# A change to a kernel

A Trainium2 kernel in Tile. Each change is traced through the code before it is run; then its result is given, and at the end why.

## The inputs

From the reference program:

~~~python
D_MODEL = 2048
BATCH = 1
SEQ = 256
DEPTH = 2
N_A_LAYERS = DEPTH // 2
N_B_LAYERS = DEPTH - N_A_LAYERS
EPS = 1e-6
SSM_EXPAND = 2
D_INNER = SSM_EXPAND * D_MODEL
SSM_HEAD_DIM = 64
SSM_HEADS = D_INNER // SSM_HEAD_DIM
SSM_GROUPS = 8
SSM_HEADS_PER_GROUP = SSM_HEADS // SSM_GROUPS
D_STATE = 128
CONV_WIDTH = 4
SSD_CHUNK = 128
D_BC = SSM_GROUPS * D_STATE
D_XBC = D_INNER + 2 * D_BC
D_IN_PROJ = D_INNER + D_XBC + SSM_HEADS
ATT_HEAD_DIM = 128
ATT_HEADS = D_MODEL // ATT_HEAD_DIM
D_ATT = ATT_HEADS * ATT_HEAD_DIM
Q_BLOCK = 128
FFN_MULT_OF = 256
D_FF = -(-8 * D_MODEL // (3 * FFN_MULT_OF)) * FFN_MULT_OF
kernel_name = 'yoco_mamba2_fox_hybrid'
_drawn_inputs = setup_inputs
def setup_inputs(seed: int = 0) -> dict:
    key = jax.random.key(seed)
    ks = jax.random.split(key, 24)
    f32 = jnp.float32
    def nrm(k, shape, scale):
        return jax.random.normal(k, shape, f32) * scale
    def gain(k, shape):
        return 1.0 + 0.02 * jax.random.normal(k, shape, f32)
    x = nrm(ks[0], (BATCH, SEQ, D_MODEL), 1.0)
    a_norm_w = gain(ks[1], (N_A_LAYERS, D_MODEL))
    a_in_proj = nrm(ks[2], (N_A_LAYERS, D_MODEL, D_IN_PROJ), D_MODEL ** -0.5)
    a_conv_w = nrm(ks[3], (N_A_LAYERS, CONV_WIDTH, D_XBC), CONV_WIDTH ** -0.5)
    a_conv_b = nrm(ks[4], (N_A_LAYERS, D_XBC), 0.02)
    dt0 = jnp.exp(jax.random.uniform(ks[5], (N_A_LAYERS, SSM_HEADS), f32, math.log(1e-3), math.log(1e-1)))
    a_dt_bias = dt0 + jnp.log(-jnp.expm1(-dt0))
    a_A_log = jnp.log(jax.random.uniform(ks[6], (N_A_LAYERS, SSM_HEADS), f32, 1.0, 16.0))
    a_D = 1.0 + 0.1 * jax.random.normal(ks[7], (N_A_LAYERS, SSM_HEADS), f32)
    a_gnorm_w = gain(ks[8], (N_A_LAYERS, D_INNER))
    a_out_proj = nrm(ks[9], (N_A_LAYERS, D_INNER, D_MODEL), D_INNER ** -0.5)
    kv_norm_w = gain(ks[10], (D_MODEL,))
    w_kvf = nrm(ks[11], (D_MODEL, 2 * D_ATT + ATT_HEADS), D_MODEL ** -0.5)
    b_f = jax.random.uniform(ks[12], (ATT_HEADS,), f32, 1.0, 4.0)
    k_norm_w = gain(ks[13], (ATT_HEAD_DIM,))
    b_norm_w = gain(ks[14], (N_B_LAYERS, D_MODEL))
    w_q = nrm(ks[15], (N_B_LAYERS, D_MODEL, D_ATT), D_MODEL ** -0.5)
    q_norm_w = gain(ks[16], (N_B_LAYERS, ATT_HEAD_DIM))
    w_o = nrm(ks[17], (N_B_LAYERS, D_ATT, D_MODEL), D_ATT ** -0.5)
    ffn_norm_w = gain(ks[18], (DEPTH, D_MODEL))
    w_gate_up = nrm(ks[19], (DEPTH, D_MODEL, 2 * D_FF), D_MODEL ** -0.5)
    w_down = nrm(ks[20], (DEPTH, D_FF, D_MODEL), D_FF ** -0.5)
    return {'x': x, 'a_norm_w': a_norm_w, 'a_in_proj': a_in_proj, 'a_conv_w': a_conv_w,
            'a_conv_b': a_conv_b, 'a_dt_bias': a_dt_bias, 'a_A_log': a_A_log, 'a_D': a_D,
            'a_gnorm_w': a_gnorm_w, 'a_out_proj': a_out_proj, 'kv_norm_w': kv_norm_w,
            'w_kvf': w_kvf, 'b_f': b_f, 'k_norm_w': k_norm_w, 'b_norm_w': b_norm_w,
            'w_q': w_q, 'q_norm_w': q_norm_w, 'w_o': w_o, 'ffn_norm_w': ffn_norm_w,
            'w_gate_up': w_gate_up, 'w_down': w_down}
def setup_inputs(seed=0):
    import zlib
    import numpy as np
    out = dict(_drawn_inputs(seed))
    spreads = {}
    factors = {'a_gnorm_w': 3.396,
     'kv_norm_w': 8.0,
     'k_norm_w': 8.0,
     'b_norm_w': 8.0,
     'q_norm_w': 8.0,
     'ffn_norm_w': 3.52}
    for name, (base, spread) in spreads.items():
        noise = np.random.default_rng([zlib.crc32(name.encode()), seed]).standard_normal(out[name].shape)
        drawn = base * np.exp(spread * noise) if base else spread * noise
        out[name] = jnp.asarray(drawn.astype(out[name].dtype))
    for name, factor in factors.items():
        out[name] = (out[name] * factor).astype(out[name].dtype)
    return out
~~~

## The kernel

This version passes the check below. Parts that the changes do not touch are left out, as marked.

~~~python
from collections import deque
from contextlib import ExitStack
import concourse.bass as bass
import concourse.tile as tile
from concourse import mybir
from concourse.masks import make_identity, make_upper_triangular
from concourse._compat import with_exitstack
F32 = mybir.dt.float32
F32R = mybir.dt.float32r
AF = mybir.ActivationFunctionType
ALU = mybir.AluOpType
AX = mybir.AxisListType
PSUM = bass.MemoryType.PSUM
DRAM = bass.MemoryType.DRAM
P = 128
T = 256
NT = T // P
DM = 2048
KD = DM // P
NB = 512
DI = 4096
G = 8
NH = 64
HPG = NH // G
HD = 64
DFF = 5632
NFB = DFF // NB
AH = 16
EPS = 1e-6
SCALE = 128.0 ** -0.5
BIG = 1e30
KT = 4
WOUT, DN0, DN1 = (4, 6), (3, 7), (3, 6, 9)
WARM = 9
RAW = 6
SPL = 4
PACE = (224, 6, 12)
LAT = 0.4
STEP = 1.3
AHEAD = (4.0, 4.0, 4.0)
C_AN, C_F0, C_KV, C_BN, C_F1 = 0, 16, 32, 48, 64
C_GN = 80
C_QW, C_KW = 112, 113
C_CW = 114
NCOLS = C_CW + 48 * 5
R_DTB, R_AL, R_D, R_BF = 0, 64, 128, 192
NROWS = 208
class Do(tuple):
    def __add__(self, other):
        return Do(tuple(self) + tuple(other))
def E(us):
    return Do((("E", us, None),))
def V(us):
    return Do((("V", us, None),))
def A(us, table=None):
    return Do((("A", us, table),))
def Q(us):
    return Do((("Q", us, None),))
EXP, SILU = "exp", "silu"
SYNC = object()
EVAC = object()
class Task:
    def __init__(self, gen, queue, ready=0.0):
        self.gen, self.queue, self.ready = gen, queue, ready
        self.done, self.evac, self.sync, self.on, self.last = False, False, False, None, "E"
class Flow:
    def __init__(self):
        self.urgent, self.mid, self.lazy = deque(), deque(), deque()
        self.at = {"E": 0.0, "A": 0.0, "V": 0.0, "Q": 0.0}
        self.table, self.current = None, None
    def spawn(self, gen, queue=None):
        q = self.urgent if queue is None else queue
        t = Task(gen, q, max(self.at["E"], self.current.ready if self.current else 0.0))
        q.append(t)
        return t
    def work(self, eng, us, ready=0.0, table=None):
        if table is not None and table != self.table:
            self.table = table
            us += 1.3
        self.at[eng] = max(self.at[eng], ready) + us
        return self.at[eng]
# ... lines 82 to 99 left out
    def waits(self, t):
        if t.on is not None and t.on.done:
            t.ready = max(t.ready, t.on.ready)
            t.on = None
        return t.on is not None
    def pump(self):
        for q, ahead in ((self.urgent, AHEAD[0]), (self.mid, AHEAD[1]), (self.lazy, AHEAD[2])):
            while q:
                t = q[0]
                now = self.at["E"]
                if t.done:
                    q.popleft()
                elif self.waits(t) or t.ready > now + (-LAT if t.sync else ahead):
                    break
                elif max(self.at["A"], self.at["V"]) > now + ahead:
                    return
                else:
                    self.advance(t)
    def finish_all(self, lazy=True):
        for q in (self.urgent, self.mid, self.lazy) if lazy else (self.urgent, self.mid):
            while q:
                self.finish(q[-1])
                q.popleft()
    def finish(self, t, evac=False):
        while not (t.evac if evac else t.done):
            first = t.queue[0]
            if first.done:
                t.queue.popleft()
            elif self.waits(first):
                self.finish(first.on)
            else:
                self.advance(first)
class Slot:
    def __init__(self, summed=False):
        self.tile, self.task, self.summed, self.sums, self.adder = None, None, summed, None, None
class Unit:
    def __init__(self, blk, kg, src, width, ks, step=2):
        self.blk, self.kg, self.src, self.width, self.ks = blk, kg, src, width, ks
        self.pieces = [list(range(a, min(a + step, len(ks)))) for a in range(0, len(ks), step)]
        self.raw, self.dead = None, False
class Sum:
    def __init__(self, one, other):
        self.one, self.other, self.tile, self.made = one, other, None, False
class Block:
    def __init__(self, xs, done, fills=None, wcol=None):
        self.xs, self.done, self.fills, self.wcol = xs, done, fills, wcol
        self.units, self.ps, self.task, self.after = [], None, None, None
class Cross:
    def __init__(self, left, right, parts, made):
        self.left, self.right, self.parts, self.made, self.ps = left, right, parts, made, {}
        self.order = "fdcaegb" if made else "dgacebf"
class Group:
    def __init__(self, cross, units, x, first, last):
        self.cross, self.units, self.x, self.first, self.last = cross, units, x, first, last
@with_exitstack
def kernel_body(ctx: ExitStack, tc: tile.TileContext, xT_d, x_d, cols_d, rows_d, wdt_d, win_d,
                     wout_d, gu0_d, dn0_d, wq_d, wk_d, wf_d, wv_d, wo_d, gu1_d, dn1_d, out_d):
    nc = tc.nc
    ctx.enter_context(tc.manual_schedule())
    const = ctx.enter_context(tc.tile_pool(name="const", bufs=1))
    slots = ctx.enter_context(tc.tile_pool(name="slots", bufs=15))
    wraw = ctx.enter_context(tc.tile_pool(name="wraw", bufs=RAW))
    wspl = ctx.enter_context(tc.tile_pool(name="wspl", bufs=SPL))
    work = ctx.enter_context(tc.tile_pool(name="work", bufs=4))
    phase = ctx.enter_context(tc.tile_pool(name="phase", bufs=1))
    small = ctx.enter_context(tc.tile_pool(name="small", bufs=4))
    acc = ctx.enter_context(tc.tile_pool(name="acc", bufs=4, space=PSUM))
    mis = ctx.enter_context(tc.tile_pool(name="mis", bufs=4, space=PSUM))
    dram = ctx.enter_context(tc.tile_pool(name="dram", bufs=1, space=DRAM))
    uid = [0]
    def nm(s):
        uid[0] += 1
        return f"{s}_{uid[0]}"
    def slot(shape, dtype=F32, name="sl"):
        return slots.tile(shape, dtype, tag="slot", name=nm(name))
    def bank(shape):
        return mis.tile(shape, F32, tag="mis", name=nm("mis"))
    def tok(name):
        return work.tile([P, NB], F32, tag="tok", name=nm(name))
    def tiny(width, name):
        return small.tile([P, width], F32, tag=f"{name}{width}", name=nm(name))
    flow = Flow()
    spawn = flow.spawn
    def split_hi(hi, src, scal=None):
        if scal is None:
            nc.scalar.copy(out=hi, in_=src)
        else:
            nc.scalar.activation(hi, src, AF.Copy, scale=scal)
    def split_lo(hi, lo, src, scal=None):
        if scal is None:
            nc.vector.tensor_tensor(out=lo, in0=src, in1=hi.bitcast(F32), op=ALU.subtract)
        else:
            nc.vector.scalar_tensor_tensor(out=lo, in0=src, scalar=scal, in1=hi.bitcast(F32),
                                           op0=ALU.mult, op1=ALU.subtract)
    def split(hi, lo, src, scal=None):
        split_hi(hi, src, scal)
        split_lo(hi, lo, src, scal)
    cols = const.tile([P, NCOLS], F32, name="cols")
    rows = const.tile([P, NROWS], F32, name="rows")
    nc.sync.dma_start(out=cols, in_=cols_d)
    table = const.tile([P, 8], F32, name="table")
    nc.vector.memset(table, 0.0)
    nc.scalar.copy(out=table, in_=table)
    ident = const.tile([P, P], F32, name="ident")
    make_identity(nc, ident)
    triu = const.tile([P, P], F32, name="triu")
    make_upper_triangular(nc, triu)
    ones = const.tile([P, P], F32, name="ones")
    nc.gpsimd.memset(ones, 1.0)
    mhalf = const.tile([P, 4], F32, name="mhalf")
    nc.gpsimd.memset(mhalf, -0.5)
    amask = const.tile([P, 2, P], F32, name="amask")
# ... lines 212 to 214 left out
    h = const.tile([P, NT, DM], F32, name="h")
    def col(i):
        return cols[:, i:i + 1]
    blocks = []
    sums = []
    def halves(b, kg, src, ks):
        w = src.rearrange("p (k n) -> p k n", n=NB)
        return [Unit(b, kg, w[:, 2 * i:2 * i + 2], NB, ks[i]) for i in range(2)]
    def wide(xs, src, done, fills=None, wcol=None):
        b = Block(xs, done, fills, wcol)
        for kg in range(len(xs)):
            b.units += halves(b, kg, src[kg], ([0, 1], [2, 3]))
        blocks.append(b)
    def narrow(xs, src, width, done, wcol=None):
        b = Block(xs, done, None, wcol)
        b.units.append(Unit(b, 0, src, width, list(range(KT * len(xs))), NB // width))
        blocks.append(b)
    def pair(xs, sources, done, fills, crossed, parts, made=False):
        both = [Block(xs, d, f) for d, f in zip(done, fills)]
        x = Cross(*both, parts, made)
        order, rights = [], []
        for kg in range(len(xs)):
            us = [halves(b, kg, src[kg], ([0, 2], [1, 3])) for b, src in zip(both, sources)]
            if kg in crossed:
                if not (made and kg > crossed[0]):
                    order += rights
                    rights = []
                (b11, b21), (b12, b22) = us
                if made:
                    c, a = Sum(b22.src, b12.src), Sum(b22.src, b21.src)
                    sums.extend((c, a))
                    first = {"f": b12, "d": b21, "c": Unit(None, kg, c, NB, [1, 3]),
                             "a": Unit(None, kg, a, NB, [1, 3]), "g": b11}
                else:
                    first = {"d": b21, "g": b11, "+": b22, "f": b12}
                order.append(Group(x, first, xs[kg], kg == crossed[0], kg == crossed[-1]))
            else:
                for b, u in zip(both, us):
                    b.units += u
                order += us[0]
                rights += us[1]
        if made and len(crossed) > 1:
            n = next(i for i in range(len(order) - 1, 0, -1) if isinstance(order[i], Group))
            both[0].after = order.pop(n)
            order.append(both[0].after)
        blocks.append(order + rights)
    def next_sum():
        new = next((v for v in sums if v.tile is None), None)
        old = next((v for v in sums if v.tile is not None and not v.made), None)
        if new is not None:
            new.tile = dram.tile([P, 2, NB], F32, name=nm("wsum"))
            nc.sync.dma_start(out=new.tile, in_=new.one)
        if old is not None:
            nc.gpsimd.dma_start(out=old.tile, in_=old.other, accum_op=ALU.add)
            old.made = True
    def slot_of(s):
        t = None
        while t is not s.task:
            t = s.task
            flow.finish(t)
        return s.tile
    def load(u, apart=False, before=None):
        u.raw = wraw.tile([P, len(u.ks), u.width], F32, tag="wraw", name=nm("wraw"))
        src = u.src
        if isinstance(src, Sum):
            while not src.made:
                next_sum()
            src = src.tile
        for js in u.pieces if apart else [range(len(u.ks))]:
            if before is not None:
                before([u.ks[j] for j in js])
            nc.sync.dma_start(out=u.raw[:, js[0]:js[-1] + 1, :], in_=src[:, js[0]:js[-1] + 1, :])
    def split_piece(u, js):
# ... lines 288 to 291 left out
        wcol = u.blk.wcol
        u.dead = js is u.pieces[-1]
        if u.width < NB:
            both = wspl.tile([P, n, 2, u.width], F32R, tag="whi", name=nm("whi"))
# ... lines 296 to 300 left out
        hi = wspl.tile([P, n, u.width], F32R, tag="whi", name=nm("whi"))
        lo = wspl.tile([P, n, u.width], F32R, tag="wlo", name=nm("wlo"))
        if wcol is None:
            split(hi, lo, raw)
        else:
            for i, j in enumerate(js):
                split(hi[:, i, :], lo[:, i, :], raw[:, i, :], col(wcol + u.kg * KT + u.ks[j]))
        return hi, lo, ready
    def split_cross(group, name):
        us = group.units
        def add(out, in0, in1):
            flow.work("V", 1.22, flow.at["E"])
            nc.vector.tensor_tensor(out=us[out].raw, in0=us[in0].raw, in1=us[in1].raw, op=ALU.add)
        if group.cross.made:
            place, dead = {"e": "c", "b": "c"}, {"f": "f", "c": "d", "a": "a", "g": "g", "b": "c"}
            early, late = {}, {"c": ("c", "c", "d"), "e": ("c", "c", "g")}
        else:
            place, dead = {"a": "d", "c": "+", "e": "d", "b": "+"}, {"c": "g", "e": "d", "b": "+", "f": "f"}
            early = {"g": ("+", "f", "+"), "c": ("d", "f", "d")}
            late = {"d": ("d", "d", "+"), "c": ("+", "g", "d")}
        src = us[place.get(name, name)].raw
        hi = wspl.tile([P, 2, NB], F32R, tag="whi", name=nm("whi"))
        lo = wspl.tile([P, 2, NB], F32R, tag="wlo", name=nm("wlo"))
        split_hi(hi, src)
        if name in early:
            add(*early[name])
        split_lo(hi, lo, src)
        ready = flow.work("V", 1.22, flow.work("A", 1.05, flow.at["E"]) + LAT)
        if name in late:
            add(*late[name])
        if name in dead:
            us[dead[name]].dead = True
        return hi, lo, ready
    def cross_step(group, name, parts):
        hi, lo, ready = parts
        flow.work("E", 0.0, ready)
        x, act = group.cross, group.x
        s = slot_of(act)
        if act.adder is not None:
# ... lines 340 to 345 left out
        ps = x.ps[name]
        def a_of(part, p):
            if name in "dgb":
                k, t = {"d": (1, 0), "g": (0, 0), "b": (0, 1)}[name]
                return s[:, part, 2 * p + k, t * P:(t + 1) * P]
            return act.sums[:, "acef".index(name), part, p, :]
# ... lines 352 to 363 left out
    def finish_block(b):
        b.task = spawn(b.done(b.ps))
        if b.fills is not None:
            b.fills.task = b.task
    def stream(pre_load, pre_split):
        pieces, units = [], []
        for b in blocks:
            for u in b.units if isinstance(b, Block) else b:
                if isinstance(u, Group):
                    pieces += [(u, n) for n in u.cross.order]
                    units += u.units.values()
                else:
                    pieces += [(u, ks) for ks in u.pieces]
                    units.append(u)
        parts = {}
        loaded, dead = [0], [0]
        def load_on():
            while dead[0] < len(units) and units[dead[0]].dead:
                dead[0] += 1
            while loaded[0] < min(dead[0] + RAW, len(units)):
                i = loaded[0]
                if i in pre_load:
                    pre_load[i]()
                pace = PACE[1] if i < PACE[0] else PACE[2]
                if i % pace == pace - 1:
                    next_sum()
                load(units[i], i == 0, load_x0 if i < 2 else None)
                loaded[0] += 1
        def split_to(n):
            for i in range(len(parts), min(n, len(pieces))):
                u, js = pieces[i]
                if i in pre_split:
                    pre_split[i]()
                parts[i] = split_cross(u, js) if isinstance(u, Group) else split_piece(u, js)
                load_on()
        load_on()
        split_to(SPL - 1)
        held = deque()
        for i, (u, ks) in enumerate(pieces):
# ... lines 403 to 422 left out
            if b.ps is None:
# ... lines 424 to 426 left out
                b.ps = [acc.tile([P, u.width], F32, tag="acc", name=nm("acc")) for _ in range(NT)]
# ... lines 428 to 446 left out
    def rsqrt_of(ss, n, width):
        ms = tiny(width, "ms")
        nc.vector.tensor_scalar(out=ms, in0=ss, scalar1=1.0 / n, scalar2=EPS, op0=ALU.mult, op1=ALU.add)
        r = tiny(width, "rs")
        nc.gpsimd.tensor_tensor(out=r, in0=ms, in1=mhalf[:, :width], op=ALU.pow)
        return r
    def sumsq(src, out1):
        nc.scalar.activation(tok("junk"), src, AF.Square, accum_out=out1)
    def to_slot(dst, src, wcol):
        s = dst.tile = slot([P, 2, KT, T], F32R, "xT")
        for half in range(2):
            ps = bank([P, 2, T])
            for f in range(2):
                for t in range(NT):
                    nc.tensor.transpose(ps[:, f, t * P:(t + 1) * P], src(t, 2 * half + f), ident)
            yield E(0.43)
            if wcol is None:
                split(s[:, 0, 2 * half:2 * half + 2, :], s[:, 1, 2 * half:2 * half + 2, :], ps)
                yield A(0.48) + V(0.6)
            else:
                for f in range(2):
                    k = 2 * half + f
                    split_hi(s[:, 0, k, :], ps[:, f, :], col(wcol + k))
                for f in range(2):
                    k = 2 * half + f
                    split_lo(s[:, 0, k, :], s[:, 1, k, :], ps[:, f, :], col(wcol + k))
                yield A(0.72) + V(0.8)
            if dst.summed:
                yield from sums_of(dst, half, ps, wcol)
    def sums_of(dst, half, ps, wcol):
        y = tok("y").rearrange("p (f t) -> p f t", t=T)
        for f in range(2):
            nc.scalar.activation(y[:, f], ps[:, f, :], AF.Copy, scale=col(wcol + 2 * half + f))
        yield A(0.9)
        yield from sums_from(dst, half, y)
    def sums_from(dst, half, y):
        if half == 0:
            dst.sums = slot([P, 4, 2, 2, P], F32R, "xS")
        s = tok("xsum").rearrange("p (n t) -> p n t", t=P)
        sub = ALU.subtract
        nc.vector.tensor_tensor(out=s[:, 0], in0=y[:, 1, P:], in1=y[:, 0, P:], op=sub)
        nc.vector.tensor_tensor(out=s[:, 1], in0=y[:, 1, :P], in1=y[:, 1, P:], op=sub)
        nc.vector.tensor_tensor(out=s[:, 2], in0=y[:, 1, :P], in1=s[:, 0], op=sub)
        nc.vector.tensor_tensor(out=s[:, 3], in0=y[:, 0, :P], in1=s[:, 2], op=sub)
        yield V(0.9)
        split(dst.sums[:, :, 0, half, :], dst.sums[:, :, 1, half, :], s)
        yield A(0.6) + V(0.6)
    def add_sums(dst):
        def run():
            if not dst.task.done:
                yield dst.task
            s = dst.tile
            for half in range(2):
                y = tok("y").rearrange("p (f t) -> p f t", t=T)
                part = [s[:, i, 2 * half:2 * half + 2, :].bitcast(F32) for i in range(2)]
                nc.vector.tensor_tensor(out=y, in0=part[0], in1=part[1], op=ALU.add)
                yield V(0.66)
                yield from sums_from(dst, half, y)
        dst.adder = spawn(run(), flow.lazy)
    def h_slot(dst, j, wcol):
        yield from to_slot(dst, lambda t, f: h[:, t, (4 * j + f) * P:(4 * j + f + 1) * P],
                           None if wcol is None else wcol + 4 * j)
    def softplus(v, n):
        tmp = tok("sp")
        av, u, z, z2 = (tmp[:, i * P:i * P + n] for i in range(4))
        nc.vector.scalar_tensor_tensor(out=av, in0=v, scalar=-1.0, in1=v, op0=ALU.mult, op1=ALU.max)
        nc.scalar.activation(u, av, AF.Exp, scale=-1.0)
        yield V(0.15) + A(0.15, EXP)
        nc.vector.tensor_scalar(out=av, in0=u, scalar1=2.0, scalar2=None, op0=ALU.add)
        nc.vector.reciprocal(out=av, in_=av)
        nc.vector.tensor_tensor(out=z, in0=u, in1=av, op=ALU.mult)
# ... lines 518 to 530 left out
    def of_h(j):
        return [[h[:, t, i * NB:(i + 1) * NB] for t in range(NT)] for i in (j, j + 1)]
    def tt(out, in0, in1, op=ALU.add):
        nc.vector.tensor_tensor(out=out, in0=in0, in1=in1, op=op)
        return V(0.66)
    def parts_to_h(j):
        def run(x):
            m, ((l0, l1), (r0, r1)), sub = x.ps, of_h(j), ALU.subtract
            v, w = tok("d"), tok("w")
            nc.scalar.copy(out=v, in_=m["d"])
            yield A(0.48)
            yield tt(l0, l0, v)
            yield tt(v, m["e"], v, sub)
            yield tt(w, m["a"], v)
            yield tt(v, m["c"], v, sub)
            yield tt(r0, r0, w)
            yield tt(w, w, m["c"], sub)
            yield tt(l1, l1, v)
            yield tt(r1, r1, w)
        return run
    def out_stage(xs, w_d, wcol, crossed, summed=(), later=()):
        ss = const.tile([P, NT, 4], F32, name=nm("ss"))
        nxt = [Slot(j in summed) for j in range(4)]
        r = [None]
        def done(j):
            def run(ps):
                for t in range(NT):
                    hb = h[:, t, j * NB:(j + 1) * NB]
                    yield tt(hb, hb, ps[t])
                yield EVAC
                nxt[j].task = spawn(take(j), flow.mid)
            return run
        def take(j):
            yield SYNC
            yield from h_slot(nxt[j], j, wcol)
            for t in range(NT):
                sumsq(h[:, t, j * NB:(j + 1) * NB], ss[:, t, j:j + 1])
                yield A(0.6)
            if j == 3:
                tot = tiny(NT, "tot")
                nc.vector.tensor_reduce(out=tot, in_=ss, axis=AX.X, op=ALU.add)
                r[0] = rsqrt_of(tot, DM, NT)
                for kg in later:
                    add_sums(nxt[kg])
        for j in (0, 2):
            pair(xs, w_d[j:j + 2], (done(j), done(j + 1)), nxt[j:j + 2], crossed, parts_to_h(j))
        return nxt, r
    def ffn_up(xs, r, gu_d, summed):
        acts = [Slot() for _ in range(NFB)]
        sub = ALU.subtract
        def parts(x):
            m = x.ps
            d, v, y, u = (tok(i) for i in ("d", "v", "y", "u"))
            x.part = d, y, v, u
            nc.scalar.copy(out=d, in_=m["d"])
            yield A(0.48)
            yield tt(v, m["e"], d, sub)
            yield tt(y, m["c"], v, sub)
        def parts_of_up(x):
            m, v, u = x.ps, *x.part[2:]
            yield tt(v, m["a"], v)
            yield tt(u, v, m["c"], sub)
        def gate(x, ps):
            for t, g in enumerate(x.part[:2]):
                yield tt(g, ps[t], g)
            yield EVAC
            yield from parts_of_up(x)
            for t, g in enumerate(x.part[:2]):
                nc.scalar.activation(g, g, AF.Silu, scale=r[0][:, t:t + 1])
                yield A(0.6, SILU)
        def up(x, ps, nb):
            g, s = x.part[:2], x.part[2:]
            for t in range(NT):
                yield tt(s[t], ps[t], s[t])
            yield EVAC
            for t in range(NT):
                nc.vector.scalar_tensor_tensor(out=s[t], in0=s[t], scalar=r[0][:, t:t + 1], in1=g[t], op0=ALU.mult, op1=ALU.mult)
                yield V(0.66)
            yield SYNC
            yield from to_slot(acts[nb], lambda t, f: s[t][:, f * P:(f + 1) * P], None)
            if nb == NFB - 1:
                for kg in summed:
                    add_sums(acts[kg])
        for nb in range(NFB):
            x = [None]
            def took(y, x=x):
                x[0] = y
                if xs[1].adder is not None:
                    flow.finish(xs[1].adder)
                return parts(y)
            pair(xs, gu_d[2 * nb:2 * nb + 2], (lambda ps, x=x: gate(x[0], ps), lambda ps, x=x, nb=nb: up(x[0], ps, nb)),
                 (None, acts[nb]), (1, 2) if 0 < nb < NFB - 1 else (2,), took, made=True)
        return acts
    ssm = phase.tile([P, 8, NH], F32, tag="c2", name="ssm")
    dt, a_t, acum = ssm[:, 0:2, :], ssm[:, 2:4, :], ssm[:, 4:6, :]
    aneg, ea = ssm[:, 6, :], ssm[:, 7, :]
    acT_d = dram.tile([NH, T], F32, name="acT_d")
    rstd = const.tile([P, NT], F32, name="rstd")
    xs1 = [Slot() for _ in range(4)]
    xraw = [None] * 4
    def load_x(kg):
        if kg % 2 == 0:
            xraw[kg] = slot([P, 2, KT, T], F32, "xraw")
            xraw[kg + 1] = xraw[kg]
        if kg > 0:
            nc.sync.dma_start(out=xraw[kg][:, kg % 2], in_=xT_d[:, kg * KT:(kg + 1) * KT, :])
    def load_x0(ks):
        nc.sync.dma_start(out=xraw[0][:, 0, ks[0]:ks[-1] + 1], in_=xT_d[:, ks[0]:ks[-1] + 1, :])
    def split_x(kg):
        def run():
            s = xs1[kg].tile = slot([P, 2, KT, T], F32R, "xT")
            for k in range(KT):
                split(s[:, 0, k, :], s[:, 1, k, :], xraw[kg][:, kg % 2, k, :], col(C_AN + kg * KT + k))
                yield A(0.4) + V(0.4)
        xs1[kg].task = spawn(run())
        return xs1[kg].task
    def stats():
        sq = [slot([P, 2, KT, T], F32, "sq") for _ in range(2)]
        for kg in range(4):
# ... lines 650 to 656 left out
        ps = bank([P, NT, 2])
# ... lines 658 to 665 left out
    def late_loads():
        nc.sync.dma_start(out=rows, in_=rows_d.partition_broadcast(P))
    x_v = x_d.rearrange("(t p) d -> p t d", p=P)
    def dt_done(psT):
        ps = yield from turn(psT, NH)
        for t in range(NT):
            for part, add in ((0, rows[:, R_DTB:R_DTB + NH]), (1, dt[:, t])):
                nc.vector.scalar_tensor_tensor(out=dt[:, t], in0=ps[:, t, part], scalar=rstd[:, t:t + 1],
                                               in1=add, op0=ALU.mult, op1=ALU.add)
        spawn(decay(), flow.mid)
        yield V(0.3)
    def turn(psT, n):
        raw = tok("nar")
        nc.scalar.copy(out=raw[:2 * n, :T], in_=psT)
        yield A(0.3)
        yield EVAC
        yield SYNC
        ps = bank([P, NT, 2, n])
        for t in range(NT):
            nc.tensor.transpose(ps[:, t].rearrange("p a n -> p (a n)"), raw[:2 * n, t * P:(t + 1) * P],
                                ident[:2 * n, :2 * n])
        yield E(0.2)
        return ps
# ... lines 689 to 718 left out
        for half in range(2):
# ... lines 720 to 742 left out
    btok = phase.tile([P, G, P], F32, tag="c4", name="btok")
    def bc_done(i):
        def run(ps):
            if i % 2 == 0:
                bc[i // 2] = slot([P, G, T], F32, "bc")
            dst = bc[i // 2][:, 4 * (i % 2):4 * (i % 2) + 4, :]
            yield stat[0]
            yield from conv_block(ps, 32 + 4 * i, dst)
            if i < 2:
                spawn(to_btok(i, dst), flow.mid)
        return run
    def to_btok(i, dst):
        yield SYNC
        pb = bank([P, 4, P])
        for f in range(4):
            nc.tensor.transpose(pb[:, f, :], dst[:, f, 0:P], ident)
        yield E(0.43)
        nc.scalar.copy(out=btok[:, 4 * i:4 * i + 4, :], in_=pb)
        yield A(0.5)
    xs_pair = [None] * 4
    def xs_of(g):
        return xs_pair[g // 2][:, g % 2]
    ssd_task = [None] * G
    def x_done(g):
        def run(ps):
            if g % 2 == 0:
                xs_pair[g // 2] = slot([P, 2, NT, NB], F32, "xs")
            xf = slot([P, 4, T], F32, "xf")
            yield from conv_block(ps, 4 * g, xf)
            spawn(x_back(g, xf), flow.mid)
        return run
    def x_back(g, xf):
        xg = xs_of(g)
        yield SYNC
        for t in range(NT):
            pt = bank([P, 4, P])
            for f in range(4):
                nc.tensor.transpose(pt[:, f, :], xf[:, f, t * P:(t + 1) * P], ident)
            yield E(0.43)
            nc.scalar.copy(out=xg[:, t], in_=pt.rearrange("p f q -> p (f q)"))
            yield A(0.5)
        ssd_task[g] = spawn(ssd(g), flow.lazy)
    def by_head(ap):
        return ap.rearrange("p (h d) -> p h d", d=HD)
    def per_head(ap):
        return ap.unsqueeze(2).to_broadcast([P, HPG, HD])
    def ssd(g):
# ... lines 790 to 808 left out
        cbm = phase.tile([P, NT, P], F32, tag="c15", name=nm("cbm"), bufs=4)
        nc.vector.tensor_tensor(out=cbm, in0=pc, in1=triu.unsqueeze(1).to_broadcast([P, NT, P]), op=ALU.mult)
        yield V(0.33)
        flow.current.ready = max(flow.current.ready, loaded)
# ... lines 813 to 851 left out
    ys = [Slot() for _ in range(G)]
    def z_done(g):
        def run(ps):
            if g >= 2:
                yield ys[g - 2].task
            zs = []
            for t in range(NT):
                z = tok("zs")
                nc.scalar.activation(z, ps[t], AF.Silu, scale=rstd[:, t:t + 1])
                zs.append(z)
                yield A(0.57, SILU)
            ys[g].task = spawn(gate_y(g, zs), flow.mid)
            if g == G - 1:
                for kg in WOUT:
                    add_sums(ys[kg])
        return run
    def gate_y(g, zs):
        yield ssd_task[g if g < 5 else G - 1]
        xg = xs_of(g)
        ssg = tiny(NT, "ssg")
        for t in range(NT):
            nc.vector.tensor_tensor(out=xg[:, t], in0=xg[:, t], in1=zs[t], op=ALU.mult)
            yield V(0.6)
        for t in range(NT):
            nc.scalar.activation(zs[t], xg[:, t], AF.Square, accum_out=ssg[:, t:t + 1])
            yield A(0.6)
        rg = rsqrt_of(ssg, NB, NT)
        yield V(0.08) + Q(0.96)
        for t in range(NT):
            nc.scalar.activation(xg[:, t], xg[:, t], AF.Copy, scale=rg[:, t:t + 1])
            yield A(0.6)
        yield SYNC
        yield from to_slot(ys[g], lambda t, f: xg[:, t, f * P:(f + 1) * P], C_GN + 4 * g)
    def load_h():
        for t in range(NT):
            nc.sync.dma_start(out=h[:, t], in_=x_v[:, t])
# ... lines 888 to 893 left out
        wide(xs1, win_d[4 + g], x_done(g))
    for g in range(G):
        wide(xs1, win_d[12 + g], z_done(g))
    xs2, r2 = out_stage(ys, wout_d, C_F0, WOUT, summed=(2,), later=(1,))
    act0 = ffn_up(xs2, r2, gu0_d, DN0)
    xsq, r3 = out_stage(act0, dn0_d, None, DN0)
    qT, kT, cub, oT = [None] * 2, [None] * 2, [None] * 2, [Slot() for _ in range(4)]
    at = {}
    def qk_done(j, wc, dst):
        def run(ps):
            if dst is qT and j == 0:
                r3sq = at["r3sq"] = phase.tile([P, NT], F32, tag="r3sq", name="r3sq")
                nc.vector.tensor_tensor(out=r3sq, in0=r3[0], in1=r3[0], op=ALU.mult)
                at["r3"] = phase.tile([P, NT], F32, tag="r3", name="r3")
                nc.vector.tensor_copy(out=at["r3"], in_=r3[0])
            if j % 2 == 0:
                dst[j // 2] = slot([P, 8, T], F32, "qkT")
            rr, r3sq = at["r3"], at["r3sq"]
            sqs = []
            for t in range(NT):
                sq = tok("sq")
                nc.scalar.activation(sq, ps[t], AF.Square)
                sqs.append(sq)
                yield A(0.48)
            rs = []
            for t in range(NT):
                s4 = tiny(4, "s")
                nc.vector.tensor_reduce(out=s4, in_=sqs[t].rearrange("p (h d) -> p h d", d=P), axis=AX.X, op=ALU.add)
                nc.vector.tensor_scalar(out=s4, in0=s4, scalar1=r3sq[:, t:t + 1], scalar2=None, op0=ALU.mult)
                rs.append(rsqrt_of(s4, P, 4))
                yield V(0.85) + Q(0.96)
            for t in range(NT):
                nc.vector.tensor_scalar(out=rs[t], in0=rs[t], scalar1=rr[:, t:t + 1], scalar2=None, op0=ALU.mult)
                nc.vector.tensor_tensor(out=sqs[t].rearrange("p (h d) -> p h d", d=P),
                                        in0=ps[t].rearrange("p (h d) -> p h d", d=P),
                                        in1=rs[t].unsqueeze(2).to_broadcast([P, 4, P]), op=ALU.mult)
                yield V(0.75)
            yield EVAC
            yield SYNC
            for t in range(NT):
                pt = bank([P, 4, P])
                for f in range(4):
                    nc.tensor.transpose(pt[:, f, :], sqs[t][:, f * P:(f + 1) * P], ident)
                yield E(0.43)
                nc.scalar.activation(dst[j // 2][:, 4 * (j % 2):4 * (j % 2) + 4, t * P:(t + 1) * P], pt, AF.Copy,
                                     scale=col(wc))
                yield A(0.57)
            if dst is kT:
                at["k", j].done, at["k", j].ready = True, flow.current.ready
            if dst is kT and j == 0:
                for i in (0, 2):
                    at["sm", i] = spawn(softmax(i), flow.lazy)
        return run
    def f_done(psT):
        ps = yield from turn(psT, AH)
        lf = phase.tile([P, NT, AH], F32, tag="lf", name="lf")
        cum = at["cum"] = phase.tile([P, NT, AH], F32, tag="cum", name="cum")
        for t in range(NT):
            for part, add in ((0, rows[:, R_BF:R_BF + AH]), (1, lf[:, t])):
                nc.vector.scalar_tensor_tensor(out=lf[:, t], in0=ps[:, t, part], scalar=at["r3"][:, t:t + 1],
                                               in1=add, op0=ALU.mult, op1=ALU.add)
        spawn(gates(lf, cum), flow.mid)
        yield V(0.2)
    def gates(lf, cum):
# ... lines 958 to 974 left out
        cuT_d = dram.tile([AH, T], F32, name="cuT_d")
# ... lines 976 to 980 left out
    PARTS = ((0, slice(0, P)), (1, slice(P, 3 * P)))
    def softmax(h0):
# ... lines 983 to 985 left out
        if h0 == 0:
            at["cm"] = phase.tile([P, 2, 3 * P], F32, tag="c4", name="cm")
# ... lines 988 to 1018 left out
        for hh in heads:
# ... lines 1020 to 1023 left out
            at["pT", hh] = phase.tile([P, 3, P], F32, tag="c15", name=nm("pT"), bufs=4)
            nc.scalar.copy(out=at["pT", hh], in_=pp[hh])
            yield A(0.37)
    def v_done(j):
        def run(ps):
            v = slot([P, NT, NB], F32, "v")
            for t in range(NT):
                nc.scalar.activation(v[:, t], ps[t], AF.Copy, scale=at["r3"][:, t:t + 1])
                yield A(0.57)
            oT[j].task = spawn(values(j, v), flow.mid)
            if j == 2:
                add_sums(oT[j])
        return run
    def values(j, v):
        s = oT[j].tile = slot([P, 2, KT, T], F32R, "oT")
        yield SYNC
        for i in range(4):
            hh = 4 * j + i
            yield at["sm", hh - hh % 2]
            yield SYNC
            pT = at["pT", hh]
            po = bank([P, T])
            vs = [v[:, t, i * P:(i + 1) * P] for t in range(NT)]
            nc.tensor.matmul(po[:, 0:P], lhsT=vs[0], rhs=pT[:, 0, :], start=True, stop=True)
            nc.tensor.matmul(po[:, P:T], lhsT=vs[0], rhs=pT[:, 1, :], start=True, stop=False)
            nc.tensor.matmul(po[:, P:T], lhsT=vs[1], rhs=pT[:, 2, :], start=False, stop=True)
            if hh % 2 == 1 and hh + 3 < AH:
                at["sm", hh + 3] = spawn(softmax(hh + 3), flow.lazy)
            yield E(0.64)
            split(s[:, 0, i, :], s[:, 1, i, :], po)
            yield A(0.4) + V(0.4)
    for j in range(4):
        at["k", j] = Task(None, None)
    for j in range(4):
        wide(xsq, wq_d[j], qk_done(j, C_QW, qT), wcol=C_BN)
    narrow(xsq, wf_d, AH, f_done, C_KV)
    for kind, j in ("k0", "v0", "k1", "v1", "k2", "k3", "v2", "v3"):
        j = int(j)
        if kind == "k":
            wide(xsq, wk_d[j], qk_done(j, C_KW, kT), wcol=C_KV)
        else:
            wide(xsq, wv_d[j], v_done(j), wcol=C_KV)
    xs4, r4 = out_stage(oT, wo_d, C_F1, (2,), summed=(2,), later=(1,))
    act1 = ffn_up(xs4, r4, gu1_d, DN1)
    out_v = out_d.rearrange("(t p) d -> p t d", p=P)
    def final(j):
        def run(ps):
            cs = slice(j * NB, (j + 1) * NB)
            for t in range(NT):
                nc.vector.tensor_tensor(out=h[:, t, cs], in0=h[:, t, cs], in1=ps[t], op=ALU.add)
                nc.sync.dma_start(out=out_v[:, t, cs], in_=h[:, t, cs])
                yield V(0.6)
        return run
# ... lines 1077 to 1091 left out
PAIRED = (0, 2, 1, 3)
def _blocks(w, order=(0, 1, 2, 3)):
    import numpy as np
    k, n = w.shape
    w = w.reshape(k // 512, KT, P, n // NB, NB)[:, order]
    return np.ascontiguousarray(w.transpose(3, 0, 2, 1, 4)).reshape(n // NB, k // 512, P, KT * NB)
def _narrow(w):
    import numpy as np
    k, n = w.shape
    return np.ascontiguousarray(w.reshape(k // P, P, n).transpose(1, 0, 2))
def _cols(v):
    return v.reshape(-1, P).T
# ... lines 1104 to 1115 left out
    def gu(w):
        g, u = _blocks(w[:, :DFF], PAIRED), _blocks(w[:, DFF:], PAIRED)
        return np.stack([g, u], axis=1).reshape(2 * NFB, 4, P, KT * NB)
# ... lines 1119 to 1137 left out
def kernel(**inputs):
# ... lines 1139 to 1145 left out
    for name, a in _layout(inputs).items():
        a = _np.ascontiguousarray(a)
        arrays[f"in_{name}_dram"] = a
        args.append(nc.dram_tensor(f"in_{name}_dram", a.shape, _mybir.dt.from_np(a.dtype), kind="ExternalInput").ap())
    args.append(nc.dram_tensor("out_0_dram", (T, DM), _mybir.dt.float32, kind="ExternalOutput").ap())
# ... lines 1151 to 1155 left out
~~~

## The check

Each version is built for the chip and then run in the instruction-level simulator with its race detector on. The run must end, and the outputs must be finite and agree with the reference within bounds. A version can fail by a data race, a semaphore race, a deadlock, NaN or inf, wrong values, a read of memory that it has not written, or a refusal by the build. The simulator fills memory that was never written with NaN and refuses most reads of bytes that still belong to an earlier tile. Tile gives a tile its slot at its first write; tiles of one tag take their slots in the order in which the code first writes them, while other ready work may be reordered; a deadlock over slots is found when the kernel is built. The race detector takes semaphore waits and drains, with what follows from them, as order. Queue order serves between TensorE's matmuls and transposes, except in the row-tile case below; on another engine it does not order a compute instruction's write after an earlier compute instruction's read, whatever the distance. It also counts as data races, when nothing orders them, two engines on one PSUM bank and 32-partition quadrant, reads included; two matmuls from different row tiles of one tiling mode into one bank and quadrant; and two Pool instructions in which different Q7 cores both read or both write the same 16 partitions, the cores being counted from each operand's start partition. A wait on an engine's compute instruction covers its earlier compute instructions. Most reads of SBUF or PSUM bytes last written under another tensor's name are refused, padding included.

## Change 1, to the kernel above

~~~diff
--- before.py
+++ after.py
@@ -30,11 +30,11 @@
 SCALE = 128.0 ** -0.5
 BIG = 1e30
 KT = 4
-WOUT, DN0, DN1 = (4, 6), (3, 7), (3, 6, 9)
+WOUT, DN0, DN1 = (2, 4, 6), (3, 7), (3, 5, 7, 9)
 WARM = 9
 RAW = 6
 SPL = 4
-PACE = (224, 6, 12)
+PACE = (24, 224, 6, 10)
 LAT = 0.4
 STEP = 1.3
 AHEAD = (4.0, 4.0, 4.0)
@@ -145,9 +145,9 @@
         self.xs, self.done, self.fills, self.wcol = xs, done, fills, wcol
         self.units, self.ps, self.task, self.after = [], None, None, None
 class Cross:
-    def __init__(self, left, right, parts, made):
-        self.left, self.right, self.parts, self.made, self.ps = left, right, parts, made, {}
-        self.order = "fdcaegb" if made else "dgacebf"
+    ORDER = "fdcaegb"
+    def __init__(self, left, right, parts):
+        self.left, self.right, self.parts, self.ps = left, right, parts, {}
 class Group:
     def __init__(self, cross, units, x, first, last):
         self.cross, self.units, self.x, self.first, self.last = cross, units, x, first, last
@@ -229,31 +229,29 @@
         b = Block(xs, done, None, wcol)
         b.units.append(Unit(b, 0, src, width, list(range(KT * len(xs))), NB // width))
         blocks.append(b)
-    def pair(xs, sources, done, fills, crossed, parts, made=False):
+    def pair(xs, sources, done, fills, crossed, parts):
         both = [Block(xs, d, f) for d, f in zip(done, fills)]
-        x = Cross(*both, parts, made)
+        x = Cross(*both, parts)
         order, rights = [], []
+        adjacent = len(crossed) > 1 and crossed[-1] == crossed[-2] + 1
         for kg in range(len(xs)):
             us = [halves(b, kg, src[kg], ([0, 2], [1, 3])) for b, src in zip(both, sources)]
             if kg in crossed:
-                if not (made and kg > crossed[0]):
+                if not (adjacent and kg == crossed[-1]):
                     order += rights
                     rights = []
                 (b11, b21), (b12, b22) = us
-                if made:
-                    c, a = Sum(b22.src, b12.src), Sum(b22.src, b21.src)
-                    sums.extend((c, a))
-                    first = {"f": b12, "d": b21, "c": Unit(None, kg, c, NB, [1, 3]),
-                             "a": Unit(None, kg, a, NB, [1, 3]), "g": b11}
-                else:
-                    first = {"d": b21, "g": b11, "+": b22, "f": b12}
+                c, a = Sum(b22.src, b12.src), Sum(b22.src, b21.src)
+                sums.extend((c, a))
+                first = {"f": b12, "d": b21, "c": Unit(None, kg, c, NB, [1, 3]),
+                         "a": Unit(None, kg, a, NB, [1, 3]), "g": b11}
                 order.append(Group(x, first, xs[kg], kg == crossed[0], kg == crossed[-1]))
             else:
                 for b, u in zip(both, us):
                     b.units += u
                 order += us[0]
                 rights += us[1]
-        if made and len(crossed) > 1:
+        if adjacent:
             n = next(i for i in range(len(order) - 1, 0, -1) if isinstance(order[i], Group))
             both[0].after = order.pop(n)
             order.append(both[0].after)
@@ -311,20 +309,12 @@
         def add(out, in0, in1):
             flow.work("V", 1.22, flow.at["E"])
             nc.vector.tensor_tensor(out=us[out].raw, in0=us[in0].raw, in1=us[in1].raw, op=ALU.add)
-        if group.cross.made:
-            place, dead = {"e": "c", "b": "c"}, {"f": "f", "c": "d", "a": "a", "g": "g", "b": "c"}
-            early, late = {}, {"c": ("c", "c", "d"), "e": ("c", "c", "g")}
-        else:
-            place, dead = {"a": "d", "c": "+", "e": "d", "b": "+"}, {"c": "g", "e": "d", "b": "+", "f": "f"}
-            early = {"g": ("+", "f", "+"), "c": ("d", "f", "d")}
-            late = {"d": ("d", "d", "+"), "c": ("+", "g", "d")}
+        place, dead = {"e": "c", "b": "c"}, {"f": "f", "c": "d", "a": "a", "g": "g", "b": "c"}
+        late = {"c": ("c", "c", "d"), "e": ("c", "c", "g")}
         src = us[place.get(name, name)].raw
         hi = wspl.tile([P, 2, NB], F32R, tag="whi", name=nm("whi"))
         lo = wspl.tile([P, 2, NB], F32R, tag="wlo", name=nm("wlo"))
-        split_hi(hi, src)
-        if name in early:
-            add(*early[name])
-        split_lo(hi, lo, src)
+        split(hi, lo, src)
         ready = flow.work("V", 1.22, flow.work("A", 1.05, flow.at["E"]) + LAT)
         if name in late:
             add(*late[name])
@@ -370,7 +360,7 @@
         for b in blocks:
             for u in b.units if isinstance(b, Block) else b:
                 if isinstance(u, Group):
-                    pieces += [(u, n) for n in u.cross.order]
+                    pieces += [(u, n) for n in Cross.ORDER]
                     units += u.units.values()
                 else:
                     pieces += [(u, ks) for ks in u.pieces]
@@ -384,8 +374,8 @@
                 i = loaded[0]
                 if i in pre_load:
                     pre_load[i]()
-                pace = PACE[1] if i < PACE[0] else PACE[2]
-                if i % pace == pace - 1:
+                pace = PACE[2] if i < PACE[1] else PACE[3]
+                if i >= PACE[0] and i % pace == pace - 1:
                     next_sum()
                 load(units[i], i == 0, load_x0 if i < 2 else None)
                 loaded[0] += 1
@@ -548,7 +538,7 @@
             yield tt(l1, l1, v)
             yield tt(r1, r1, w)
         return run
-    def out_stage(xs, w_d, wcol, crossed, summed=(), later=()):
+    def out_stage(xs, w_d, wcol, crossed, summed=()):
         ss = const.tile([P, NT, 4], F32, name=nm("ss"))
         nxt = [Slot(j in summed) for j in range(4)]
         r = [None]
@@ -570,8 +560,6 @@
                 tot = tiny(NT, "tot")
                 nc.vector.tensor_reduce(out=tot, in_=ss, axis=AX.X, op=ALU.add)
                 r[0] = rsqrt_of(tot, DM, NT)
-                for kg in later:
-                    add_sums(nxt[kg])
         for j in (0, 2):
             pair(xs, w_d[j:j + 2], (done(j), done(j + 1)), nxt[j:j + 2], crossed, parts_to_h(j))
         return nxt, r
@@ -615,11 +603,9 @@
             x = [None]
             def took(y, x=x):
                 x[0] = y
-                if xs[1].adder is not None:
-                    flow.finish(xs[1].adder)
                 return parts(y)
             pair(xs, gu_d[2 * nb:2 * nb + 2], (lambda ps, x=x: gate(x[0], ps), lambda ps, x=x, nb=nb: up(x[0], ps, nb)),
-                 (None, acts[nb]), (1, 2) if 0 < nb < NFB - 1 else (2,), took, made=True)
+                 (None, acts[nb]), (1, 2) if 0 < nb < NFB - 1 else (2,), took)
         return acts
     ssm = phase.tile([P, 8, NH], F32, tag="c2", name="ssm")
     dt, a_t, acum = ssm[:, 0:2, :], ssm[:, 2:4, :], ssm[:, 4:6, :]
@@ -861,9 +847,10 @@
                 zs.append(z)
                 yield A(0.57, SILU)
             ys[g].task = spawn(gate_y(g, zs), flow.mid)
-            if g == G - 1:
+            if g >= G - 2:
                 for kg in WOUT:
-                    add_sums(ys[kg])
+                    if (kg < G - 2) == (g == G - 2):
+                        add_sums(ys[kg])
         return run
     def gate_y(g, zs):
         yield ssd_task[g if g < 5 else G - 1]
@@ -894,7 +881,7 @@
         wide(xs1, win_d[4 + g], x_done(g))
     for g in range(G):
         wide(xs1, win_d[12 + g], z_done(g))
-    xs2, r2 = out_stage(ys, wout_d, C_F0, WOUT, summed=(2,), later=(1,))
+    xs2, r2 = out_stage(ys, wout_d, C_F0, WOUT, summed=(1, 2))
     act0 = ffn_up(xs2, r2, gu0_d, DN0)
     xsq, r3 = out_stage(act0, dn0_d, None, DN0)
     qT, kT, cub, oT = [None] * 2, [None] * 2, [None] * 2, [Slot() for _ in range(4)]
@@ -1063,7 +1050,7 @@
             wide(xsq, wk_d[j], qk_done(j, C_KW, kT), wcol=C_KV)
         else:
             wide(xsq, wv_d[j], v_done(j), wcol=C_KV)
-    xs4, r4 = out_stage(oT, wo_d, C_F1, (2,), summed=(2,), later=(1,))
+    xs4, r4 = out_stage(oT, wo_d, C_F1, (2,), summed=(1, 2))
     act1 = ffn_up(xs4, r4, gu1_d, DN1)
     out_v = out_d.rearrange("(t p) d -> p t d", p=P)
     def final(j):
~~~

### Trace

1. The diff, in order.
- Constants: `WOUT` becomes (2, 4, 6), `DN1` (3, 5, 7, 9), and `PACE` four numbers.
- `Cross`: `made` goes, and one `ORDER` "fdcaegb" serves all.
- `pair`: every crossed `kg` now makes two `Sum`s (DRAM tiles). Deferral of the last group applies only if the last two crossed `kg` are adjacent.
- `split_cross`: only the former made branch stays (tags `whi`, `wlo`, `wraw`).
- `stream`: `Cross.ORDER`; pace indices move by one, with a floor of 24.
- `out_stage`: `later` goes; `summed=(1, 2)` makes `to_slot` build the sums (tags `slot`, `tok`).
- `ffn_up`: the finish of `xs[1].adder` goes, and so does `made=True`.
- `z_done`: adders for `ys[2]`, `ys[4]` are spawned at g=6, for `ys[6]` at g=7.

2. Are the operands of the seven products still the same in `out_stage`? Old path: "d" uses b21, then `late` makes d = b21+b22 (used by "a"). `early` at "g" makes + = b12+b22 (used by "c"). `early` at "c" makes d = b12+b21+b22 (used by "e"), and `late` at "c" makes + = b11+b12+b21+b22 (used by "b"). New path: `Sum(b22.src, b12.src)` is c, `Sum(b22.src, b21.src)` is a, `late` at c gives c+d = b12+b21+b22 for "e", and `late` at e adds b11 for "b". All seven are equal. `parts_to_h` reads d, e, a, c by name, and its algebra (v=e-d, w=a+v, c-v, w-c) matches `parts` and `parts_of_up`, so the order change leaves the result alone.

3. Is any raw weight overwritten or freed early? Order f, d, c, a, e, g, b: d dies at "c" after the add that reads it; g dies at "g", after "e" read it; c dies at "b". A group has five units, and loading runs to `dead[0] + RAW` with RAW = 6, so even with f still live all five are loaded. The late add writes c after `split(hi, lo, src)` read it; Tile tracks that write-after-read. No hole here.

4. Do the DRAM sums exist before their load? `load` runs `while not src.made: next_sum()`. The first call copies `new.one` to the tile; the next finds it as `old` and adds. `old` is chosen before `new.tile` is set, so a tile is never added to in the call that creates it. When no new one is left, `old` is still served. The copy and accumulate both touch one Tile tile, so Tile puts a semaphore between them; the Trainium skill asks for exactly that wait on accumulating DMAs. The accumulate goes out from gpsimd, as the skill requires. Shapes are [P, 2, NB] on both sides. The floor of 24 delays work only.

5. Non-adjacent crossings: (2,4,6) gives `adjacent` False, so `order` is L0 L1 R0 R1 G2 L3 R3 G4 L5 R5 G6 L7 R7. (3,5,7,9) likewise. (1,2) in `ffn_up` is adjacent, so the deferral stays there. (2,) gives False. `rights` is flushed before each group as the old unmade path did. Sums are appended in the order of the groups.

6. Slots (15), z phase and `wout`. `xs1` holds 4. By `ys[5]`, pairs 0 and 1 are released; pairs 2 and 3 hold 2; `bc` has gone because `gate_y` waits for `ssd_task[G - 1]`. With `ys[0..5]` that is 4+2+6 = 12, plus two early sums 14. Pair 2 then goes; `ys[6]` and `ys[7]` bring at most 15, and `xs1` is released after z block 7. During `wout`: 8 + 3 = 11; `xs2[0]`, `xs2[1]` and its sums make 14. `xs2[2]` is written only after L7 of the second pair, when earlier `ys` are finished with. The count fits.

7. Slots in the ffn. xs 4 + sums 2 = 6; `acts[8]` is written during pair 9, giving 15; `acts[9]` during pair 10, when the kg=1 sums are no longer needed (`(2,)` there), 15 again. For `DN1`: 11 + 4 sums = 15, with `xs4` free. For `DN0`, 11 + 2 + `xsq[0..1]` = 15. Exactly full, but no more.

8. Who writes `act.sums` for kg=1 now? `to_slot` with `dst.summed`, inside the task that `slot_of(act)` finishes, so the removed finish in `took` had only an adder to wait for, and none exists for `xs[1]`. The four `tok` tiles held by `parts` thus meet no adder's `y` and `xsum`.

9. `tok` has 4 buffers. At g=6, (kg < 6) selects 2 and 4; at g=7 it selects 6; each once. Could an early adder take `tok` while `zs(5)` and `zs(6)` hold all four? The adder sits in `lazy` behind `ssd(7)`: z_done(6) waits for `ys[4].task`, which in `mid` follows `x_back(7)`. If `ssd(7)` were still open then, `gate_y(5)` would wait for it, and the lazy loop of `pump` could go straight on to the adder; its add on VectorE would wait for `zs(5)`, whose reader comes later on that queue. That would be a deadlock.

10. Is that state reached? It needs `ssd(7)` unfinished at the end of z_done(6). If it is finished, `mid` is pumped before `lazy`, `gate_y(5)` passes its zs reads before `yield SYNC`, and 2 + 2 toks fit. A break of `mid` on readiness nearly always coincides with `lazy` returning on the A/V bound. The bodies of `ssd` and the pacing in `stream` are partly left out, so this stays possible, not shown. Six z blocks of matmul time lie between `x_done(7)` and there, which makes a late `ssd(7)` unlikely.

11. PSUM: the four products d, e, a, c live from the first group to the last, now from kg=2. How their banks and pending transposes are arranged is in the left-out lines of `cross_step` and `stream`. `DN1` already held them over kg 3 to 9 and `WOUT` over 4 to 6; any remaining `gate_y` would have to finish sooner. Unseen, no fault shown.

12. Precision: two more crossed `kg` add some fp32 rounding in a hi/lo split product; small against what the ffn pairs already do.

13. Weighing: algebra, sums, units and slots close. The riskiest new access is the early adder's `tok` tile, closed by the wait on `ys[g - 2].task` and the queue order if `ssd(7)` is finished by then. A slot deadlock there is the leading failure; a pass is the forecast.

Verdict before the run: it passes the check (chance of passing: 68 in 100).

### Result

The version deadlocked.

~~~text
DeadlockException: Deadlock detected!
Tile wraw_771_4421 (needed by I-4422, InstDMACopy from kernel.py::284) is waiting for a slot of tag 'wraw' of pool 'wraw' (bufs=6); all of that tag's slots are held by wraw_741_4262, wraw_744_4280, wraw_751_4304, wraw_754_4325, wraw_757_4345, wraw_760_4363.
Tile y_765_4404 (needed by I-4405, InstTensorTensor from kernel.py::492) is waiting for a slot of tag 'tok' of pool 'work' (bufs=4); all of that tag's slots are held by zs_709_4073, zs_710_4075, zs_747_4296, zs_748_4298.
If the tiles on a line above must be live at the same time, raise bufs= for their tag or give some of them another tag.
  line 1138, in kernel: with _tile.TileContext(nc) as tc:
~~~

## Trying a fix

Step 9 found it: `y_765_4404` is the early adder's tile, and `zs_709_4073`, `zs_710_4075`, `zs_747_4296`, `zs_748_4298` fit `zs(5)` and `zs(6)`. A repair must hold adders until `gate_y(6)` ends; waiting on `ys[G - 2].task` keeps the early spawn and also covers `zs(6)` beside `zs(7)`.

~~~diff
--- before.py
+++ after.py
@@ -482,8 +482,9 @@
         split(dst.sums[:, :, 0, half, :], dst.sums[:, :, 1, half, :], s)
         yield A(0.6) + V(0.6)
-    def add_sums(dst):
+    def add_sums(dst, after=None):
+        first = after or dst
         def run():
-            if not dst.task.done:
-                yield dst.task
+            if not first.task.done:
+                yield first.task
             s = dst.tile
             for half in range(2):
@@ -851,5 +852,5 @@
                 for kg in WOUT:
                     if (kg < G - 2) == (g == G - 2):
-                        add_sums(ys[kg])
+                        add_sums(ys[kg], ys[G - 2])
         return run
     def gate_y(g, zs):
~~~

`mid` runs in order, so a finished `ys[6].task` means that `ys[2]` and `ys[4]` are made and the reads of `zs(5)` and `zs(6)` are traced. Only `zs(7)` can then hold `tok` tiles, two of four, which leaves two for `y` and `xsum`. Slots reach 4 + 7 + 1 + 2 = 14 before `ys[7]`. The four products now opening at kg=2 rest on left-out lines and could hide a second deadlock; a pass is more likely. Chance of passing: 66 in 100.

The patched version passed the check.

The run confirms that the two edits together close the `tok` cycle; it does not show which two z blocks the four `zs` holders came from, and the patched version was not run on a chip. "must hold adders until `gate_y(6)` ends" is too strong: once that gate's last uses of `zs`, the Square activations that write into it, are queued, waiting through its `to_slot` is unnecessary, and the message itself offers more `bufs=` or another tag. The patch removes the fault and gives up starting the first two adders beside `gate_y(5)` or `gate_y(6)`.

## Why change 1 failed

A tile's slot comes free only after its last use, and with each engine's order fixed by `tc.manual_schedule()`, a reader queued behind the instruction that waits for the slot can never run unless another slot of the tag comes free. Here the adder's add into `y` and the `gate_y` multiplies that read `zs` are both on VectorE, whose queue is in order, and the add came first. Before the change the adders were spawned after z_done(7) had waited on `ys[5].task`, hence on `ssd_task[G - 1]`. `wraw_771_4421` likely waits in consequence, since later `split_lo` reads queue on VectorE too.

On a chip. The build stops while the instructions are being ordered, so no program exists and nothing reaches a chip.

The trace in hindsight. Step 10 went wrong. Step 9 had derived a cycle that fits the message; step 10 set it aside with "Six z blocks of matmul time" and "makes a late `ssd(7)` unlikely". Elapsed matmul time is no ordering.

The printed waits show how little is guaranteed: z_done(6) yields `ys[4].task`, and gate_y(4) needs only `ssd_task[4]`, because of `g if g < 5 else G - 1`. No printed wait makes ssd(7) finish before the early adders are spawned.

Step 10's remark that a break of `mid` "nearly always coincides" with a lazy return is also unsupported: ssd raises `flow.current.ready` to at least `loaded`, and a gate that waited on ssd takes over that time, while `pump` returns only on A and V. Step 13 then called the access closed by the wait on `ys[g - 2].task` and by "the queue order" if ssd(7) is finished. At g=6 that wait covers no later gate than gate_y(4). The order of `lazy` does end ssd(7) before an adder runs, but nothing printed puts the `zs` reads of gate_y(5) between the two. The patched version puts a wait, `ys[G - 2].task`, where the trace had an estimate.

To carry over. When a spawn that takes a slot of a shared tag moves to an earlier block, list which waits still guarantee that the tag's present holders have had their last uses, reads and writes, queued; a cycle found on paper can be closed by such a wait, by code that always queues those uses first, or by more buffers or another tag, not by an estimate of elapsed time.
